# Early loading of the first expert's weights at the end of the mixer phase, with the sync queue's expert loop split into helpers and started at expert 1

A Trainium2 kernel in raw Bass, reviewed for correctness before it was run.

## The reference

~~~python
import math
import jax, jax.numpy as jnp
from jax import lax
import numpy as np
D_MODEL = 1024
BATCH = 1
SEQ = 2048
DEPTH = 1
D_MIX = D_MODEL
GLA_WIDTH = D_MIX // 2
GLA_HEADS = 4
GLA_DV = GLA_WIDTH // GLA_HEADS
GLA_DK = GLA_DV // 2
GLA_KW = GLA_HEADS * GLA_DK
GLA_GATE_RANK = 16
GLA_GATE_NORM = 16.0
SSD_WIDTH = D_MIX - GLA_WIDTH
SSD_HEADDIM = 64
SSD_HEADS = SSD_WIDTH // SSD_HEADDIM
SSD_GROUPS = 2
SSD_HPG = SSD_HEADS // SSD_GROUPS
SSD_STATE = 128
SSD_CONV = 4
SSD_CONV_CH = SSD_WIDTH + 2 * SSD_GROUPS * SSD_STATE
CHUNK = 64
IN_SPLITS = [GLA_KW, GLA_KW, GLA_WIDTH, GLA_WIDTH, GLA_GATE_RANK,
             SSD_WIDTH, SSD_CONV_CH, SSD_HEADS]
D_IN = sum(IN_SPLITS)
N_EXPERTS = 32
TOP_K = 4
D_FF = D_MODEL
SWIGLU_LIMIT = 7.0
SWIGLU_ALPHA = 1.702
EPS = 1e-6
GROUP_EPS = 1e-5
kernel_name = "hymba_gla_ssd_moe_block"
def rmsnorm(x, w, eps=EPS):
    xf = x.astype(jnp.float32)
    y = xf * lax.rsqrt(jnp.mean(xf * xf, axis=-1, keepdims=True) + eps)
    return (y * w.astype(jnp.float32)).astype(x.dtype)
def gla_chunked(q, k, v, log_a):
    bsz, seqlen, heads, _ = q.shape
    dv = v.shape[-1]
    n = seqlen // CHUNK
    def to_chunks(t):
        return jnp.moveaxis(t.reshape(bsz, n, CHUNK, heads, t.shape[-1]), 1, 0).transpose(0, 1, 3, 2, 4)
    bcum = jnp.cumsum(to_chunks(log_a), axis=3)
    mask = jnp.tril(jnp.ones((CHUNK, CHUNK), bool))[:, :, None]
    def step(state, inp):
        qc, kc, vc, bc = inp
        inter = jnp.einsum('bhcd,bhdv->bhcv', qc * jnp.exp(bc), state)
        diff = bc[:, :, :, None, :] - bc[:, :, None, :, :]
        decay = jnp.where(mask, jnp.exp(jnp.where(mask, diff, 0.0)), 0.0)
        scores = jnp.einsum('bhid,bhjd,bhijd->bhij', qc, kc, decay)
        intra = jnp.einsum('bhij,bhjv->bhiv', scores, vc)
        b_last = bc[:, :, -1, :]
        state = state * jnp.exp(b_last)[..., None] + jnp.einsum(
            'bhcd,bhcv->bhdv', kc * jnp.exp(b_last[:, :, None, :] - bc), vc)
        return state, inter + intra
    s0 = jnp.zeros((bsz, heads, q.shape[-1], dv), jnp.float32)
    _, o = lax.scan(step, s0, (to_chunks(q), to_chunks(k), to_chunks(v), bcum))
    return o.transpose(1, 0, 3, 2, 4).reshape(bsz, seqlen, heads, dv)
def ssd_chunked(x, dt, a_neg, bm, cm):
    bsz, seqlen = x.shape[:2]
    n = seqlen // CHUNK
    def to_chunks(t):
        return jnp.moveaxis(t.reshape(bsz, n, CHUNK, *t.shape[2:]), 1, 0)
    acum = jnp.cumsum(to_chunks(dt * a_neg), axis=2)
    mask = jnp.tril(jnp.ones((CHUNK, CHUNK), bool))[None, :, :, None, None]
    def step(state, inp):
        xc, dtc, ac, bc, cc = inp
        seg = ac[:, :, None] - ac[:, None, :]
        lmat = jnp.where(mask, jnp.exp(jnp.where(mask, seg, 0.0)), 0.0)
        cb = jnp.einsum('bign,bjgn->bijg', cc, bc)
        intra = jnp.einsum('bijg,bijgh,bjghp->bighp', cb, lmat, xc * dtc[..., None])
        inter = jnp.einsum('bign,bghpn->bighp', cc, state) * jnp.exp(ac)[..., None]
        a_last = ac[:, -1]
        wgt = jnp.exp(a_last[:, None] - ac) * dtc
        state = state * jnp.exp(a_last)[..., None, None] + jnp.einsum(
            'bjgn,bjgh,bjghp->bghpn', bc, wgt, xc)
        return state, intra + inter
    s0 = jnp.zeros((bsz, SSD_GROUPS, SSD_HPG, SSD_HEADDIM, SSD_STATE), jnp.float32)
    _, y = lax.scan(step, s0, (to_chunks(x), to_chunks(dt), acum, to_chunks(bm), to_chunks(cm)))
    return jnp.moveaxis(y, 0, 1).reshape(x.shape)
def moe_ffn(h, router_w, router_b, w_gate, b_gate, w_up, b_up, w_down, b_down):
    bsz, seqlen, d = h.shape
    hf = h.reshape(-1, d)
    t = hf.shape[0]
    logits = hf.astype(jnp.float32) @ router_w.astype(jnp.float32) + router_b.astype(jnp.float32)
    top_vals, top_idx = lax.top_k(logits, TOP_K)
    gates = jax.nn.softmax(top_vals, axis=-1)
    flat_e = top_idx.reshape(-1)
    order = jnp.argsort(flat_e)
    tok = order // TOP_K
    sorted_e = flat_e[order]
    group_sizes = jnp.bincount(flat_e, length=N_EXPERTS).astype(jnp.int32)
    xs = hf[tok]
    gate = lax.ragged_dot(xs, w_gate, group_sizes) + b_gate[sorted_e]
    up = lax.ragged_dot(xs, w_up, group_sizes) + b_up[sorted_e]
    gate = jnp.minimum(gate, SWIGLU_LIMIT)
    up = jnp.clip(up, -SWIGLU_LIMIT, SWIGLU_LIMIT)
    act = (up + 1.0) * (gate * jax.nn.sigmoid(SWIGLU_ALPHA * gate))
    out = lax.ragged_dot(act, w_down, group_sizes) + b_down[sorted_e]
    wsel = gates.reshape(-1)[order].astype(out.dtype)
    y = jnp.zeros((t, d), out.dtype).at[tok].add(out * wsel[:, None])
    return y.reshape(bsz, seqlen, d).astype(h.dtype)
def setup_inputs(seed: int = 0) -> dict:
    key = jax.random.key(seed)
    ks = jax.random.split(key, 24)
    f32 = jnp.float32
    def nrm(k, shape, fan_in):
        return jax.random.normal(k, shape, f32) * (fan_in ** -0.5)
    def gain(k, shape):
        return 1.0 + 0.02 * jax.random.normal(k, shape, f32)
    dt = jnp.exp(jax.random.uniform(ks[9], (DEPTH, SSD_HEADS), f32, math.log(1e-3), math.log(1e-1)))
    return {
        "x": jax.random.normal(ks[0], (BATCH, SEQ, D_MODEL), f32),
        "norm_mix_w": gain(ks[1], (DEPTH, D_MODEL)),
        "w_in": nrm(ks[2], (DEPTH, D_MODEL, D_IN), D_MODEL),
        "gla_w_alpha_up": nrm(ks[3], (DEPTH, GLA_GATE_RANK, GLA_KW), GLA_GATE_RANK),
        "gla_b_alpha": 0.1 * jax.random.normal(ks[4], (DEPTH, GLA_KW), f32) + 2.0,
        "gla_norm_w": gain(ks[5], (DEPTH, GLA_WIDTH)),
        "ssd_conv_w": nrm(ks[6], (DEPTH, SSD_CONV, SSD_CONV_CH), SSD_CONV),
        "ssd_conv_b": 0.02 * jax.random.normal(ks[7], (DEPTH, SSD_CONV_CH), f32),
        "ssd_dt_bias": dt + jnp.log(-jnp.expm1(-dt)),
        "ssd_A_log": jnp.log(jax.random.uniform(ks[10], (DEPTH, SSD_HEADS), f32, 1.0, 16.0)),
        "ssd_D": gain(ks[11], (DEPTH, SSD_HEADS)),
        "ssd_norm_w": gain(ks[12], (DEPTH, SSD_WIDTH)),
        "w_out": nrm(ks[13], (DEPTH, D_MIX, D_MODEL), D_MIX),
        "norm_ffn_w": gain(ks[14], (DEPTH, D_MODEL)),
        "router_w": nrm(ks[15], (DEPTH, D_MODEL, N_EXPERTS), D_MODEL),
        "router_b": 0.01 * jax.random.normal(ks[16], (DEPTH, N_EXPERTS), f32),
        "moe_w_gate": nrm(ks[17], (DEPTH, N_EXPERTS, D_MODEL, D_FF), D_MODEL),
        "moe_b_gate": 0.02 * jax.random.normal(ks[18], (DEPTH, N_EXPERTS, D_FF), f32),
        "moe_w_up": nrm(ks[19], (DEPTH, N_EXPERTS, D_MODEL, D_FF), D_MODEL),
        "moe_b_up": 0.02 * jax.random.normal(ks[20], (DEPTH, N_EXPERTS, D_FF), f32),
        "moe_w_down": nrm(ks[21], (DEPTH, N_EXPERTS, D_FF, D_MODEL), D_FF),
        "moe_b_down": 0.02 * jax.random.normal(ks[22], (DEPTH, N_EXPERTS, D_MODEL), f32),
        "final_norm_w": gain(ks[23], (D_MODEL,)),
    }
def reference(x, norm_mix_w, w_in, gla_w_alpha_up, gla_b_alpha, gla_norm_w, ssd_conv_w, ssd_conv_b,
              ssd_dt_bias, ssd_A_log, ssd_D, ssd_norm_w, w_out, norm_ffn_w, router_w, router_b,
              moe_w_gate, moe_b_gate, moe_w_up, moe_b_up, moe_w_down, moe_b_down, final_norm_w):
    bsz, seqlen, _ = x.shape
    f32 = jnp.float32
    split_pts = list(np.cumsum(IN_SPLITS)[:-1])
    for l in range(DEPTH):
        h = rmsnorm(x, norm_mix_w[l])
        proj = h @ w_in[l]
        q, k, v, g, a_low, z, xbc, dt_raw = jnp.split(proj, split_pts, axis=-1)
        qh = q.astype(f32).reshape(bsz, seqlen, GLA_HEADS, GLA_DK) * (GLA_DK ** -0.5)
        kh = k.astype(f32).reshape(bsz, seqlen, GLA_HEADS, GLA_DK)
        vh = v.astype(f32).reshape(bsz, seqlen, GLA_HEADS, GLA_DV)
        log_a = jax.nn.log_sigmoid((a_low @ gla_w_alpha_up[l] + gla_b_alpha[l]).astype(f32)) / GLA_GATE_NORM
        o = gla_chunked(qh, kh, vh, log_a.reshape(bsz, seqlen, GLA_HEADS, GLA_DK))
        o = o * lax.rsqrt(jnp.mean(o * o, axis=-1, keepdims=True) + GROUP_EPS)
        gla_out = o.reshape(bsz, seqlen, GLA_WIDTH) * gla_norm_w[l].astype(f32) * jax.nn.silu(g.astype(f32))
        conv = lax.conv_general_dilated(
            xbc, ssd_conv_w[l][:, None, :], window_strides=(1,), padding=[(SSD_CONV - 1, 0)],
            dimension_numbers=('NWC', 'WIO', 'NWC'), feature_group_count=SSD_CONV_CH)
        xbc_act = jax.nn.silu((conv + ssd_conv_b[l]).astype(f32))
        xs, bm, cm = jnp.split(xbc_act, [SSD_WIDTH, SSD_WIDTH + SSD_GROUPS * SSD_STATE], axis=-1)
        xs = xs.reshape(bsz, seqlen, SSD_GROUPS, SSD_HPG, SSD_HEADDIM)
        bm = bm.reshape(bsz, seqlen, SSD_GROUPS, SSD_STATE)
        cm = cm.reshape(bsz, seqlen, SSD_GROUPS, SSD_STATE)
        dt = jax.nn.softplus(dt_raw.astype(f32) + ssd_dt_bias[l].astype(f32))
        dt = dt.reshape(bsz, seqlen, SSD_GROUPS, SSD_HPG)
        a_neg = -jnp.exp(ssd_A_log[l].astype(f32)).reshape(SSD_GROUPS, SSD_HPG)
        y = ssd_chunked(xs, dt, a_neg, bm, cm)
        y = y + ssd_D[l].astype(f32).reshape(SSD_GROUPS, SSD_HPG)[..., None] * xs
        y = y.reshape(bsz, seqlen, SSD_WIDTH) * jax.nn.silu(z.astype(f32))
        yg = y.reshape(bsz, seqlen, SSD_GROUPS, SSD_WIDTH // SSD_GROUPS)
        yg = yg * lax.rsqrt(jnp.mean(yg * yg, axis=-1, keepdims=True) + GROUP_EPS)
        ssd_out = yg.reshape(bsz, seqlen, SSD_WIDTH) * ssd_norm_w[l].astype(f32)
        mixed = jnp.concatenate([gla_out, ssd_out], axis=-1).astype(x.dtype)
        x = x + mixed @ w_out[l]
        h2 = rmsnorm(x, norm_ffn_w[l])
        x = x + moe_ffn(h2, router_w[l], router_b[l], moe_w_gate[l], moe_b_gate[l],
                        moe_w_up[l], moe_b_up[l], moe_w_down[l], moe_b_down[l])
    return rmsnorm(x, final_norm_w)
_drawn_inputs = setup_inputs
def setup_inputs(seed=0):
    import zlib
    import numpy as np
    out = dict(_drawn_inputs(seed))
    spreads = {}
    factors = {'gla_norm_w': 2.925,
     'moe_b_gate': 7.698,
     'moe_b_up': 8.0,
     'moe_b_down': 7.262,
     'final_norm_w': 2.91}
    for name, (base, spread) in spreads.items():
        noise = np.random.default_rng([zlib.crc32(name.encode()), seed]).standard_normal(out[name].shape)
        drawn = base * np.exp(spread * noise) if base else spread * noise
        out[name] = __import__('jax').numpy.asarray(drawn.astype(out[name].dtype))
    for name, factor in factors.items():
        out[name] = (out[name] * factor).astype(out[name].dtype)
    return out
~~~

## The kernel before

This version passed the check below.

Parts that the change does not touch are left out, as marked.

~~~python
from contextlib import ExitStack
import numpy as np
import concourse.bass as bass
from concourse import mybir
ALU = mybir.AluOpType
ACT = mybir.ActivationFunctionType
F32 = mybir.dt.float32
I32 = mybir.dt.int32
U32 = mybir.dt.uint32
BF16 = mybir.dt.bfloat16
F32R = mybir.dt.float32r
P = 128
D = 1024
KD = D // P
SEQ = 2048
TILES = SEQ // P
HALF = 512
KW = 256
GW = 512
GH, DK, DV = 4, 64, 128
RANK = 16
SW = 512
SH, SHD, SG, NST = 8, 64, 2, 128
HPG = SH // SG
CH = 1024
TAPS = 4
DIN = 3096
O_QK, O_V, O_G, O_A, O_Z, O_XS, O_BC, O_DT = 0, 512, 1024, 1536, 1552, 2064, 2576, 3088
E = 32
TOPK = 4
F = 1024
LIMIT, ALPHA = 7.0, 1.702
EPS, GEPS = 1e-6, 1e-5
GATE_NORM = 16.0
SLOTS = E * SEQ
BIG = 3.0e38
RING = 4
UNITS = 8
ACTS_AT = 3
ESAT = 1.0e18
N_COLUMNS = (4 + TAPS) * KD
SHARED = [(0, KW), (KW, SH), (KW + SH, SH), (KW + 2 * SH, SH), (KW + 3 * SH, E)]
N_SHARED = KW + 3 * SH + E
STEPS = {
# ... lines 45 to 54 left out
    "act_ssd": ["xT", "nexp", "nln", "sig", "e16", "tok", "elt", "sq", "lnv", "rstd"],
    "dve_ssd": ["carry", "c0", "c1", "c2", "c3", "sat", "act", "cbm", "m", "xdt", "xw", "y0", "y1",
                "yd", "y2", "y", "dec", "state", "mixed"],
    "act_gz": ["nexp", "nln", "sig"],
# ... lines 59 to 66 left out
MSTEPS = {
# ... lines 68 to 70 left out
    "pe_tx": ["x0", "x1"],
    "pe_dn": ["c0", "c1", "c2", "c3"],
    "act_hi": [f"u{i}" for i in range(8)],
    "dve_lo": [f"u{i}" for i in range(8)],
    "act_xhi": ["x0", "x1"],
    "dve_xlo": ["x0", "x1"],
    "dve_tab": ["tabm", "tabb"],
    "dve_xT": ["x0", "x1"],
    "dve_a0": ["g", "gm", "u", "um", "p", "a"],
    "dve_a1": ["g", "gm", "u", "um", "p", "a"],
    "act_s": ["s0", "s1"],
    "act_aT": ["a0", "a1"],
    "dve_y": ["y0", "y1"],
    "act_y": ["y"],
}
def build(nc, x, columns, shared, w_in, gla_w_alpha_up, w_out, router_w, moe_w_gate, moe_b_gate, moe_w_up, moe_b_up, moe_w_down, moe_b_down, final_norm_w, out):
    with ExitStack() as ctx:
        def sb(name, shape, dt=F32):
            return ctx.enter_context(nc.sbuf_tensor(name, [P] + shape, dt))
        def ps(name, cols=HALF):
            return ctx.enter_context(nc.psum_tensor(name, [P, cols], F32))
        def sem(name):
            return ctx.enter_context(nc.semaphore(name))
        xacc_d = nc.dram_tensor("xacc_d", [SEQ + P, D], F32, kind="Internal").ap()
        h2_d = nc.dram_tensor("h2_d", [SEQ + P, D], F32, kind="Internal").ap()
        tab_d = nc.dram_tensor("tab_d", [SLOTS, 2], I32, kind="Internal").ap()
        wbig = sb("wbig", [KD * DIN])
        win = wbig[:, :].rearrange("p (k n) -> p k n", k=KD)
        wg = wbig[:, 0:8192].rearrange("p (k n) -> p k n", k=KD)
        wu = wbig[:, 8192:16384].rearrange("p (k n) -> p k n", k=KD)
        wd = wbig[:, 16384:24576].rearrange("p (k n) -> p k n", k=KD)
        wo_t = sb("wo_t", [KD * D])
        wo = wo_t[:, :].rearrange("p (k n) -> p k n", k=KD)
        bg_b, bu_b, bd_b = (wo_t[:, i * D:(i + 1) * D] for i in range(3))
        ident = sb("ident", [P])
        mid2 = sb("mid2", [2])
# ... lines 107 to 119 left out
        nti = hot[:, 0:2, :].bitcast(I32)
        ends = hot[:, 2, :].bitcast(I32)
        MO = 3 * D
        tab = sb("tab", [2], I32)
# ... lines 124 to 134 left out
        with ExitStack() as phase_a:
            def pa(name, shape, dt=F32):
                return phase_a.enter_context(nc.sbuf_tensor(name, [P] + shape, dt))
# ... lines 138 to 165 left out
            xw = pa("xw", [SW])
            e16 = pa("e16", [2 * SH])
            yb, yd = qk, xdt
            sst = pa("sst", [SW])
            e1 = pa("e1", [KW]); e2 = pa("e2", [KW]); e3 = pa("e3", [KW])
            alT = e1
            zb, zl, la = e3, e2, e3
            eb = pa("eb", [2, 2])
            qT = pa("qT", [GH, P])
            kT = pa("kT", [2, P])
            sc = pa("sc", [GH, P])
            gst = pa("gst", [2, DV])
            gsp = pa("gsp", [2, DV])
            stg = pa("stg", [3 * GH])
            sts = pa("sts", [3 * SG])
            mixed = pa("mixed", [D])
            xres = pa("xres", [D])
            hp = pa("hp", [TOPK, E]); slotf = pa("slotf", [TOPK]); sloti = pa("sloti", [TOPK], I32)
            nt = hp
        whi = sb("whi", [RING, 2, 2, HALF], F32R)
        wlo = sb("wlo", [RING, 2, 2, HALF], F32R)
        xhi = sb("xhi", [KD, P], F32R)
        xlo = sb("xlo", [KD, P], F32R)
        fin = wbig[:, 0:TILES * D].rearrange("p (t d) -> p t d", t=TILES)
        squares = wbig[:, TILES * D:TILES * D + TILES * D // 2].bitcast(BF16).rearrange("p (t d) -> p t d", t=TILES)
        fst = wo_t[:, D:D + 3 * TILES]
        pp = [ps("pp0"), ps("pp1")]
        tp = ps("tp", 2 * HALF)
        seg = ps("seg", 2 * HALF)
        pg = ps("pg")
        pm = ps("pm")
        p_zz, p_cb = pm[:, 0:256], pm[:, 0:256]
        p_e16, p_eb = pm[:, 256:272], pm[:, 272:276]
        p_lg, p_pre, p_cnt, p_sm = pm[:, 288:320], pm[:, 320:352], pm[:, 352:384], pm[:, 384:408]
        S = {n: sem(n) for n in list(STEPS) + list(MSTEPS)}
        ALLSTEPS = {**STEPS, **MSTEPS}
        where = {f"{s}.{k}": (s, i) for s, ks in ALLSTEPS.items() for i, k in enumerate(ks)}
        turn = {s: 0 for s in ALLSTEPS}
        def done(inst, step):
            s, i = where[step]
            assert turn[s] % len(ALLSTEPS[s]) == i, (step, turn[s])
            turn[s] += 1
            inst.then_inc(S[s], 1)
        def after(eng, step, n):
            s, i = where[step]
            if isinstance(n, int) and n < 0:
                return
            first = len(MSTEPS[s]) if s in MSTEPS else 0
            eng.wait_ge(S[s], n * len(ALLSTEPS[s]) + (i + 1 + first))
        d_const = sem("d_const")
        d_win = {c: sem(f"d_win_{c}") for c in ("sm", "xs", "bc", "qk", "v", "g", "z")}
        d_wout = sem("d_wout")
        d_x, d_xres, d_x2, d_h2 = sem("d_x"), sem("d_xres"), sem("d_x2"), sem("d_h2")
        d_tabinit, d_spare, d_slots = sem("d_tabinit"), sem("d_spare"), sem("d_slots")
        setup_p, setup_v, setup_a = sem("setup_p"), sem("setup_v"), sem("setup_a")
        tiles_known = sem("tiles_known")
        d_gu = [[sem(f"d_gu{h}{c}") for c in range(4)] for h in range(2)]
        d_dn = [sem(f"d_dn{c}") for c in range(4)]
        d_bg, d_bu, d_bd = sem("d_bg"), sem("d_bu"), sem("d_bd")
        d_tab, d_gather, d_scatter = sem("d_tab"), sem("d_gather"), sem("d_scatter")
        moe_pool, gate_ran = sem("moe_pool"), sem("gate_ran")
        d_fin, d_fw, d_out = [sem(f"d_fin{c}") for c in range(4)], sem("d_fw"), sem("d_out")
        f_act, f_dve, f_cnt = sem("f_act"), sem("f_dve"), sem("f_cnt")
        block = ctx.enter_context(nc.Block())
        N_CONST = 4
        POOL_SETUP, DVE_SETUP, ACT_SETUP = 11, 15, 1
        def parameters_ready(eng):
            eng.wait_ge(d_const, 16 * N_CONST)
            eng.wait_ge(setup_p, POOL_SETUP)
            eng.wait_ge(setup_v, DVE_SETUP)
        def unit(i):
            h, c = i // 4, i % 4
            return wbig[:, 0:2 * KD * D].rearrange("p (m k n) -> p m k n", m=2, k=KD)[
                :, :, 2 * c:2 * c + 2, h * HALF:(h + 1) * HALF]
        def expert_loops(eng, tile):
            with eng.Fori(0, E) as e:
                first = eng.value_load(ends[0:1, bass.ds(e, 1)], min_val=0, max_val=E + 4 * TILES)
                last = eng.value_load(nti[0:1, 0, bass.ds(e, 1)], min_val=1, max_val=E + 4 * TILES)
                with eng.Fori(first, last) as g:
                    tile(e, g, first)
        @block.sync
        def _(sp):
            sp.dma_start(xin[:, :], x[0, 0:P, :]).then_inc(d_x, 16)
            small = [
                (cols[:, :], columns),
                (shr[:, :], shared[0].partition_broadcast(P)),
                (w_up[0:RANK, :], gla_w_alpha_up[0]),
                (rw[:, :, :], router_w[0].rearrange("(k p) e -> p k e", p=P)),
            ]
            assert len(small) == N_CONST
            for dst, src in small:
                sp.dma_start(dst, src).then_inc(d_const, 16)
            wv = w_in[0].rearrange("(k p) n -> p k n", p=P)
            sp.dma_start(win[:, :, O_A:O_A + RANK], wv[:, :, O_A:O_A + RANK]).then_inc(d_win["sm"], 16)
            sp.dma_start(win[:, :, O_DT:O_DT + SH], wv[:, :, O_DT:O_DT + SH]).then_inc(d_win["sm"], 16)
            for c, o in (("xs", O_XS), ("bc", O_BC), ("qk", O_QK), ("v", O_V), ("g", O_G), ("z", O_Z)):
                sp.dma_start(win[:, :, o:o + HALF], wv[:, :, o:o + HALF]).then_inc(d_win[c], 16)
            sp.dma_start(wo[:, :, :], w_out[0].rearrange("(k p) n -> p k n", p=P)).then_inc(d_wout, 16)
            def body(t, cur=True, lag=True, more=True):
                u = t - 1
                if cur and more:
                    after(sp, "pe_in.tx", t)
                    sp.dma_start(xin[:, :], x[0, bass.ds((t + 1) * P, P), :]).then_inc(d_x, 16)
                if lag:
                    if isinstance(u, int) and u == 0:
                        sp.wait_ge(d_spare, 32)
                    else:
                        sp.wait_ge(d_x2, u * 16)
                        after(sp, "act_out.h2", u - 1)
                    sp.dma_start(xres[:, :], x[0, bass.ds(u * P, P), :]).then_inc(d_xres, 16)
                    after(sp, "dve_out.x2b", u)
                    sp.dma_start(xacc_d[bass.ds(u * P, P), :], xres[:, :]).then_inc(d_x2, 16)
                    after(sp, "act_out.h2", u)
                    sp.dma_start(h2_d[bass.ds(u * P, P), :], mixed[:, :]).then_inc(d_h2, 16)
            body(0, lag=False)
            body(1)
            with sp.Fori(2, TILES - 1) as t:
                body(t)
            body(TILES - 1, more=False)
            after(sp, "pe_in.z", TILES - 1)
            body(TILES, cur=False)
            sp.wait_ge(tiles_known, 1)
            after(sp, "pe_out.op1", TILES - 1)
            with sp.Fori(0, E) as e:
                n = sp.value_load(ends[0:1, bass.ds(e, 1)], min_val=0, max_val=E + 4 * TILES)
                gv = moe_w_gate[0, bass.ds(e, 1)].rearrange("e (k p) f -> p (e k) f", p=P)
                uv = moe_w_up[0, bass.ds(e, 1)].rearrange("e (k p) f -> p (e k) f", p=P)
                dv = moe_w_down[0, bass.ds(e, 1)].rearrange("e (k p) f -> p (e k) f", p=P)
                for h in range(2):
                    fs = slice(h * HALF, (h + 1) * HALF)
                    for c in range(4):
                        k2 = slice(2 * c, 2 * c + 2)
                        after(sp, f"dve_lo.u{4 * h + c}", n - 1)
                        sp.dma_start(wg[:, k2, fs], gv[:, k2, fs]).then_inc(d_gu[h][c], 16)
                        sp.dma_start(wu[:, k2, fs], uv[:, k2, fs]).then_inc(d_gu[h][c], 16)
                after(sp, "dve_a1.g", n - 1)
                sp.dma_start(bg_b, moe_b_gate[0, bass.ds(e, 1), :].to_broadcast([P, F])).then_inc(d_bg, 16)
                after(sp, "dve_a1.u", n - 1)
                sp.dma_start(bu_b, moe_b_up[0, bass.ds(e, 1), :].to_broadcast([P, F])).then_inc(d_bu, 16)
                for c in range(4):
                    k2 = slice(2 * c, 2 * c + 2)
                    after(sp, f"pe_dn.c{c}", n - 1)
                    sp.dma_start(wd[:, k2, :], dv[:, k2, :]).then_inc(d_dn[c], 16)
                after(sp, "dve_y.y1", n - 1)
                sp.dma_start(bd_b, moe_b_down[0, bass.ds(e, 1), :].to_broadcast([P, D])).then_inc(d_bd, 16)
            n = sp.value_load(nti[0:1, 0, E - 1:E], min_val=1, max_val=E + 4 * TILES)
            after(sp, "pe_dn.c3", n - 1)
            after(sp, "dve_y.y1", n - 1)
            sp.dma_start(wo_t[:, 0:D], final_norm_w.partition_broadcast(P)).then_inc(d_fw, 16)
            sp.wait_ge(d_scatter, n * 16 + 16)
            for c in range(4):
                sp.dma_start(fin[:, 4 * c:4 * c + 4, :],
                             xacc_d[4 * c * P:4 * (c + 1) * P, :].rearrange("(t p) d -> p t d", p=P)).then_inc(d_fin[c], 16)
            for t in range(TILES):
                sp.wait_ge(f_dve, t + 1)
                sp.dma_start(out[0, t * P:(t + 1) * P, :], fin[:, t, :]).then_inc(d_out, 16)
            sp.wait_ge(d_out, 16 * TILES)
        @block.gpsimd
        def _(pool):
            def made(inst):
                inst.then_inc(setup_p, 1)
            made(pool.memset(ones[:, :], 1.0))
            made(pool.memset(ident[:, :], 0.0))
            made(pool.memset(m_le[:, :], 1.0))
            made(pool.memset(m_gt[:, :], 1.0))
            made(pool.memset(mid2[:, :], 1.0))
            pool.memset(gate_op[:, :], 0.0).then_inc(gate_ran, 1)
            made(pool.iota(iot[:, 0:E], pattern=[[1, E]], base=0, channel_multiplier=0))
            made(pool.iota(iot[:, E:E + 1], pattern=[[0, 1]], base=0, channel_multiplier=1))
            pool.wait_ge(setup_p, 7)
            made(pool.affine_select(out=ident[:, :], in_=ident[:, :], compare_op=ALU.not_equal, fill=1.0,
                                    base=0, pattern=[[-1, P]], channel_multiplier=1))
            made(pool.affine_select(out=m_le[:, :], in_=m_le[:, :], compare_op=ALU.is_ge, fill=0.0,
                                    base=0, pattern=[[1, P]], channel_multiplier=-1))
            made(pool.affine_select(out=m_gt[:, :], in_=m_gt[:, :], compare_op=ALU.is_ge, fill=0.0,
                                    base=-1, pattern=[[-1, P]], channel_multiplier=1))
            made(pool.affine_select(out=mid2[:, 0:1], in_=mid2[:, 0:1], compare_op=ALU.is_ge, fill=0.0,
                                    base=P // 2 - 1, pattern=[[0, 1]], channel_multiplier=-1))
            tini = ramp[:, :, :].rearrange("p a b -> p (a b)").bitcast(I32).rearrange("p (s two) -> p s two", two=2)
            pool.memset(tini, 0).then_inc(moe_pool, 1)
            pool.wait_ge(moe_pool, 1)
            pool.iota(tini[:, :, 0], pattern=[[0, 4], [1, P]], base=SEQ, channel_multiplier=0).then_inc(moe_pool, 1)
            pool.memset(xres[:, :], 0.0).then_inc(moe_pool, 1)
            pool.wait_ge(moe_pool, 3)
            pool.dma_start(tab_d.rearrange("(p s) two -> p (s two)", p=P),
                           tini.rearrange("p s two -> p (s two)")).then_inc(d_tabinit, 16)
            pool.dma_start(xacc_d[SEQ:SEQ + P, :], xres[:, :]).then_inc(d_spare, 16)
            pool.dma_start(h2_d[SEQ:SEQ + P, :], xres[:, :]).then_inc(d_spare, 16)
            pool.wait_ge(d_tabinit, 16)
            def own_wait(n):
# ... lines 356 to 358 left out
            def slots(u):
# ... lines 360 to 362 left out
                for k in range(TOPK):
                    pool.indirect_dma_start(
                        out=tab_d, out_offset=bass.IndirectOffsetOnAxis(ap=sloti[:, k:k + 1].bitcast(U32), axis=0),
                        in_=pair[:, k, :].bitcast(I32), in_offset=None).then_inc(d_slots, 16)
            with pool.Fori(0, TILES) as u:
                slots(u)
            pool.wait_ge(d_slots, 16 * TOPK * TILES)
# ... lines 370 to 373 left out
            def fetch(g, row):
                after(pool, "dve_tab.tabm", g - 1)
                own_wait(3 * g + TILES)
                pool.dma_start(tab[:, :], tab_d[bass.ds(row, P), :]).then_inc(d_tab, 16)
                pool.wait_ge(d_tab, g * 16 + 16)
                after(pool, "pe_tx.x1", g - 1)
                own_wait(3 * g + (TILES + 1))
                pool.indirect_dma_start(
                    out=xg, out_offset=None, in_=h2_d,
                    in_offset=bass.IndirectOffsetOnAxis(ap=tab[:, 0:1].bitcast(U32), axis=0)).then_inc(d_gather, 16)
            def add_rows(g):
                after(pool, "act_y.y", g - 1)
                after(pool, "dve_tab.tabb", g - 1)
                own_wait(3 * g + (TILES + 2))
                pool.indirect_dma_start(
                    out=xacc_d, out_offset=bass.IndirectOffsetOnAxis(ap=tabb[:, 0:1].bitcast(U32), axis=0),
                    in_=yout, in_offset=None, compute_op=ALU.add).then_inc(d_scatter, 16)
            def tile(e, g, first):
# ... lines 392 to 395 left out
            expert_loops(pool, tile)
            n = pool.value_load(nti[0:1, 0, E - 1:E], min_val=1, max_val=E + 4 * TILES)
            fetch(n, 0)
            add_rows(n)
        @block.scalar
        def _(act):
# ... lines 402 to 414 left out
            def copy(dst, src, step):
                done(act.activation(dst, src, ACT.Copy), step)
            def body(t, cur=True, lag=True, more=True):
                u = t - 1
                if cur:
                    after(act, "dve_dt.dtb", t)
                    done(act.activation(dtl[:, :], dt0[:, :], ACT.Abs), "act_dt.abs")
# ... lines 422 to 435 left out
                if lag:
# ... lines 437 to 440 left out
                    done(act.activation(mixed[:, :], xres[:, :], ACT.Copy, scale=sto[:, 2:3]), "act_out.h2")
                if cur:
                    after(act, "pe_in.qk", t)
                    after(act, "dve_ssd.mixed", t - 1)
# ... lines 445 to 470 left out
                    done(act.activation(e3[:, :], pg[:, KW:], ACT.Exp, scale=1.0 / GATE_NORM), "act_gla.e3")
                if cur:
                    after(act, "pe_gla.tqk", t)
                    q4 = qT[:, :, :].rearrange("p (b h) i -> p b h i", h=2)
                    for h in range(2):
                        r = slice(h * DK, (h + 1) * DK)
                        act.activation(q4[r, :, h, :], tp[r, 0:2 * P].rearrange("p (b i) -> p b i", b=2), ACT.Copy)
                    copy(kT[:, :, :], tp[:, 2 * P:4 * P].rearrange("p (b i) -> p b i", b=2), "act_gla.qkT")
                if lag:
                    after(act, "dve_rt.neg", u)
                    done(act.activation(ex[:, :], top[:, 0:TOPK], ACT.Exp, bias=neg[:, 0:1],
                                        accum_out=exs[:, 0:1]), "act_rt.exp")
                if cur:
                    after(act, "pe_ssd.tact", t)
                    copy(tok[:, :], tp[:, 0:SW + SG * NST], "act_ssd.tok")
# ... lines 486 to 518 left out
            body(1)
            with act.Fori(2, TILES - 1) as t:
                body(t)
            body(TILES - 1, more=False)
            body(TILES, cur=False)
            for s in ("act_s", "act_aT", "act_hi", "act_xhi"):
                act.drain().then_inc(S[s], len(MSTEPS[s]))
            act.wait_ge(tiles_known, 1)
            act.wait_ge(d_x2, 16 * TILES)
            act.wait_ge(d_h2, 16 * TILES)
            act.wait_ge(d_slots, 16 * TOPK * TILES)
            def weights_hi(e, g, units):
                for i in units:
                    act.wait_ge(d_gu[i // 4][i % 4], e * 32 + 32)
                    after(act, f"pe_gu{1 - i // 4}.c{i % 4}", g - 1 if i < RING else g)
                    done(act.activation(whi[:, i % RING], unit(i), ACT.Copy), f"act_hi.u{i}")
# ... lines 535 to 540 left out
            def weigh(g):
                after(act, "dve_y.y1", g)
                done(act.activation(yout, yout, ACT.Copy, scale=tabb[:, 1:2].bitcast(F32)), "act_y.y")
            rows_hi(0)
# ... lines 545 to 559 left out
            expert_loops(act, tile)
            n = act.value_load(nti[0:1, 0, E - 1:E], min_val=1, max_val=E + 4 * TILES)
            weigh(n - 1)
            for t in range(TILES):
# ... lines 564 to 566 left out
                if t % 4 == 3:
                    c = slice(t - 3, t + 1)
                    act.wait_ge(f_act, t + 1 + 2 * (t // 4))
                    act.activation(fst[:, TILES:][:, c], fst[:, c], ACT.Ln, bias=epsx[:, 0:1], scale=1.0 / D).then_inc(f_act, 1)
# ... lines 571 to 573 left out
        def _(dve):
# ... lines 575 to 600 left out
            def heads(ap8, n, w):
                return ap8.unsqueeze(2).to_broadcast([P, n, w])
            def over(ap, n):
                return ap.unsqueeze(1).to_broadcast([P, n, ap.shape[-1]])
            def v3(ap, n):
                return ap.rearrange("p (n w) -> p n w", n=n)
            def body(t, cur=True, lag=True):
                u = t - 1
                if cur:
                    after(dve, "pe_in.tx", t)
                    after(dve, "pe_in.z", t - 1)
# ... lines 612 to 615 left out
                if lag:
                    after(dve, "act_gla.rstd", u)
                    after(dve, "dve_gz.gz", u)
                    if not (isinstance(u, int) and u == 0):
                        dve.wait_ge(d_h2, u * 16)
                        after(dve, "pe_out.th2", u - 1)
                    for h in range(GH):
                        hs = slice(h * DV, (h + 1) * DV)
                        i = dve.scalar_tensor_tensor(out=mixed[:, hs], in0=pg[:, hs], scalar=stg[:, 8 + h:9 + h],
                                                     in1=gz[:, 0, hs], op0=ALU.mult, op1=ALU.mult)
                    done(i, "dve_gla.mixed")
                    after(dve, "act_ssd.rstd", u)
                    for g in range(SG):
                        gs = slice(g * 256, (g + 1) * 256)
                        i = dve.tensor_scalar(mixed[:, GW + g * 256:GW + (g + 1) * 256], yb[:, gs],
                                              sts[:, 4 + g:5 + g], None, ALU.mult)
                    done(i, "dve_ssd.mixed")
                if cur:
                    after(dve, "pe_in.small", t)
                    done(dve.tensor_copy(al[:, :], p_sm[:, 0:RANK]), "dve_dt.al")
# ... lines 636 to 645 left out
                    after(dve, "dve_dt.dta", t)
                    if isinstance(t, int) and t == 0:
                        dve.wait_ge(d_tabinit, 16)
                    after(dve, "pe_ssd.intra", t - 1)
                    tt(ramp[:, :, :], over(m_le[:, :], SH), heads(dta[:, :], SH, P), ALU.mult, "dve_dt.ramp")
                if lag:
# ... lines 652 to 656 left out
                    done(i, "dve_out.mT")
                if cur:
                    after(dve, "act_ssd.xT", t)
                    after(dve, "dve_ssd.carry", t)
# ... lines 661 to 673 left out
                if lag:
# ... lines 675 to 678 left out
                    tt(xres[:, HALF:D], pp[1][:, :], xres[:, HALF:D], ALU.add, "dve_out.x2b")
                if cur:
                    after(dve, "pe_gla.zz", t)
                    after(dve, "pe_gla.state", t - 1)
# ... lines 683 to 692 left out
                if lag:
# ... lines 694 to 697 left out
                    done(i, "dve_out.h2T")
                if cur:
                    after(dve, "act_gla.e3", t)
                    after(dve, "act_ev.qk", t)
# ... lines 702 to 705 left out
                    after(dve, "dve_gla.state", t - 1)
                    tt(gsp[:, :, :], gst[:, :, :], eb[:, :, 0:1].to_broadcast([P, 2, DV]), ALU.mult, "dve_gla.sp")
                if lag:
                    R = "dve_rt."
                    after(dve, "pe_out.lg", u)
                    tt(lg[:, :], p_lg, rb_b, ALU.add, R + "lg")
                    if not (isinstance(u, int) and u == 0):
                        dve.wait_ge(d_slots, u * (16 * TOPK))
                    after(dve, R + "lg", u)
                    done(dve.tensor_copy(pair[:, :, 0].bitcast(I32), tokf[:, :].to_broadcast([P, TOPK])), R + "tok")
                    done(dve.max(out=top[:, :], in_=lg[:, :]), R + "top")
                    after(dve, R + "top", u)
# ... lines 718 to 740 left out
                    done(dve.tensor_scalar(tokf[:, :], tokf[:, :], float(P), None, ALU.add), R + "tokn")
                if cur:
                    after(dve, "pe_gla.scores", t)
                    done(dve.scalar_tensor_tensor(out=sc[:, :, :], in0=v3(pg[:, :], GH), scalar=BIG,
# ... lines 745 to 752 left out
                    tt(r4, elt[:, :, :].rearrange("p (g h) i -> p g h i", g=SG),
                       cbm[:, :, :].unsqueeze(2).to_broadcast([P, SG, HPG, P]), ALU.mult, "dve_ssd.m")
                    after(dve, "act_ssd.tok", t)
                    tt(v3(xdt[:, :], SH), v3(tok[:, 0:SW], SH), heads(dt_[:, :], SH, SHD), ALU.mult, "dve_ssd.xdt")
                    after(dve, "dve_ssd.xdt", t)
                    tt(v3(xw[:, :], SH), v3(xdt[:, :], SH), elt[:, :, P - 1:P].to_broadcast([P, SH, SHD]), ALU.mult,
                       "dve_ssd.xw")
                    after(dve, "act_gz.sig", t)
# ... lines 761 to 764 left out
                    after(dve, "dve_ssd.y0", t)
                    tt(yb[:, :], seg[:, 0:HALF], yb[:, :], ALU.add, "dve_ssd.y1")
                    tt(v3(yd[:, :], SH), v3(tok[:, 0:SW], SH), heads(dd_b, SH, SHD), ALU.mult, "dve_ssd.yd")
                    after(dve, "dve_ssd.yd", t)
# ... lines 769 to 771 left out
                    tt(yb[:, :], yb[:, :], gz[:, 1, :], ALU.mult, "dve_ssd.y")
                    tt(gst[:, :, :], gst[:, :, :], eb[:, :, 1:2].to_broadcast([P, 2, DV]), ALU.mult, "dve_gla.dec")
                    after(dve, "dve_gla.dec", t)
                    after(dve, "pe_gla.state", t)
                    for b in range(2):
                        for h in range(2):
                            r = slice(h * DK, (h + 1) * DK)
                            c = b * 256 + h * DV
                            i = dve.tensor_tensor(gst[r, b, :], pp[0][r, c:c + DV], gst[r, b, :], ALU.add)
# ... lines 781 to 786 left out
            body(1)
            with dve.Fori(2, TILES) as t:
                body(t)
            body(TILES, cur=False)
            cnt_steps = [0]
            def step(inst):
# ... lines 793 to 804 left out
            step(dve.tensor_tensor(nt[:, 2, :], nt[:, 1, :], nt[:, 0, :], ALU.subtract))
            step(dve.tensor_copy(ends, nt[:, 2, :]))
            step(dve.tensor_copy(nti[:, 0, :], nt[:, 1, :]))
            for eng_wait in range(1):
                dve.drain().then_inc(tiles_known, 1)
            after(dve, "pe_out.op1", TILES - 1)
            for s in ("dve_tab", "dve_xT", "dve_a0", "dve_a1", "dve_lo", "dve_xlo"):
                dve.drain().then_inc(S[s], len(MSTEPS[s]))
            def rows_T(g):
                for b in range(2):
                    after(dve, f"pe_tx.x{b}", g)
                    after(dve, f"dve_xlo.x{b}", g - 1)
                    if b == 1:
                        after(dve, "dve_a1.a", g - 1)
                    tt(xraw[b].rearrange("p (k i) -> p k i", k=4), v3(tp[:, b * HALF:(b + 1) * HALF], 4),
                       heads(fw[:, 4 * b:4 * b + 4], 4, P), ALU.mult, f"dve_xT.x{b}")
            def rows_lo(g):
                for b in range(2):
                    kb = slice(4 * b, 4 * b + 4)
                    after(dve, f"act_xhi.x{b}", g)
                    tt(xlo[:, kb, :], xraw[b].rearrange("p (k i) -> p k i", k=4), xhi[:, kb, :].bitcast(F32),
                       ALU.subtract, f"dve_xlo.x{b}")
            def weights_lo(g, units):
                for i in units:
                    after(dve, f"act_hi.u{i}", g)
                    tt(wlo[:, i % RING], unit(i), whi[:, i % RING].bitcast(F32), ALU.subtract, f"dve_lo.u{i}")
            def add_bias(g):
                after(dve, "pe_dn.c3", g)
                tt(yout[:, 0:HALF], pg[:, :], bd_b[:, 0:HALF], ALU.add, "dve_y.y0")
                tt(yout[:, HALF:], pm[:, :], bd_b[:, HALF:], ALU.add, "dve_y.y1")
            rows_T(0)
            rows_lo(0)
            def tile(e, g, first):
# ... lines 838 to 843 left out
                for h in range(2):
                    hs = slice(h * HALF, (h + 1) * HALF)
                    pgate, pup = (pp[0][:, :], pp[1][:, :]) if h == 0 else (seg[:, 0:HALF], seg[:, HALF:])
                    A = f"dve_a{h}."
                    after(dve, f"pe_gu{h}.c3", g)
                    dve.wait_ge(d_bg, e * 16 + 16)
                    tt(gbuf, pgate, bg_b[:, hs], ALU.add, A + "g")
                    after(dve, A + "g", g)
                    done(dve.tensor_scalar(gbuf, gbuf, LIMIT, None, ALU.min), A + "gm")
                    if h == 0:
                        weights_lo(g, range(7, 8))
                    dve.wait_ge(d_bu, e * 16 + 16)
                    tt(ubuf, pup, bu_b[:, hs], ALU.add, A + "u")
                    after(dve, A + "u", g)
                    done(dve.tensor_scalar(ubuf, ubuf, LIMIT, -LIMIT, ALU.min, ALU.max), A + "um")
# ... lines 859 to 865 left out
                    if h == 0:
                        after(dve, "dve_tab.tabm", g)
                        dve.wait_ge(d_scatter, g * 16 + 16)
                        done(dve.tensor_copy(tabb[:, :], tabm[:, :]), "dve_tab.tabb")
                        dve.wait_ge(d_bd, e * 16 + 16)
                rows_T(g + 1)
                rows_lo(g + 1)
            expert_loops(dve, tile)
            n = dve.value_load(nti[0:1, 0, E - 1:E], min_val=1, max_val=E + 4 * TILES)
            add_bias(n - 1)
            dve.wait_ge(d_fw, 16)
# ... lines 877 to 881 left out
        def _(pe):
# ... lines 883 to 891 left out
            def chunk(t, name, bank, o):
                if isinstance(t, int) and t == 0:
                    pe.wait_ge(d_win[name], 16)
                done(project(pp[bank][:, :], win, o, HALF, hT), f"pe_in.{name}")
            def body(t, cur=True, lag=True):
                u = t - 1
                if cur:
                    after(pe, "act_norm.xn", t)
                    after(pe, "act_ssd.tok", t - 1)
                    transposes(8, lambda b: xin[:, b * P:(b + 1) * P], "pe_in.tx")
                    after(pe, "dve_hT.hT", t)
                    if isinstance(t, int) and t == 0:
                        pe.wait_ge(d_win["sm"], 32)
                    after(pe, "dve_ssd.cbm", t - 1)
# ... lines 906 to 909 left out
                if lag:
                    after(pe, "dve_gla.mixed", u)
                    after(pe, "dve_ssd.mixed", u)
                    after(pe, "dve_hT.hT" if cur else "act_ssd.tok", t if cur else u)
                    transposes(8, lambda b: mixed[:, b * P:(b + 1) * P], "pe_out.tm")
                if cur:
                    after(pe, "act_ev.z", t - 1)
                    chunk(t, "bc", 1, O_BC)
# ... lines 918 to 921 left out
                if lag:
                    after(pe, "dve_out.mT", u)
                    if isinstance(u, int) and u == 0:
                        pe.wait_ge(d_wout, 16)
                    after(pe, "act_ev.xs" if cur else "dve_gla.state", t if cur else u)
                    done(project(pp[0][:, :], wo, 0, HALF, mT), "pe_out.op0")
                if cur:
                    after(pe, "act_ssd.xT", t)
                    after(pe, "dve_dt.al", t)
                    i = pe.transpose(tp[0:RANK, 0:P], al[:, :], ident[:, :])
                    done(i, "pe_gla.ta")
                if lag:
                    after(pe, "act_ev.bc" if cur else "act_ev.z", t if cur else u)
                    done(project(pp[1][:, :], wo, HALF, HALF, mT), "pe_out.op1")
                if cur:
                    after(pe, "dve_out.x2a" if lag else "act_ev.xs", u if lag else t)
                    chunk(t, "qk", 0, O_QK)
# ... lines 939 to 953 left out
                if lag:
                    after(pe, "act_out.h2", u)
                    transposes(8, lambda b: mixed[:, b * P:(b + 1) * P], "pe_out.th2")
                if cur:
                    after(pe, "act_ev.qk", t)
                    chunk(t, "g", 0, O_G)
# ... lines 960 to 1036 left out
            for s in ("pe_gu0", "pe_gu1", "pe_ta", "pe_tx", "pe_dn"):
                pe.drain().then_inc(S[s], len(MSTEPS[s]))
            def rows(g, b):
                if b == 0:
                    pe.wait_ge(d_gather, g * 16 + 16)
                for k in range(4):
                    kk = 4 * b + k
# ... lines 1044 to 1052 left out
            def tile(e, g, first):
# ... lines 1054 to 1076 left out
                for k in range(KD):
# ... lines 1078 to 1083 left out
                    if k % 2 == 0:
                        pe.wait_ge(d_dn[k // 2], e * 16 + 16)
                    pe.matmul(pg[:, :], actT[:, k, :], wd[:, k, 0:HALF], start=(k == 0), stop=(k == KD - 1))
                    i = pe.matmul(pm[:, :], actT[:, k, :], wd[:, k, HALF:], start=(k == 0), stop=(k == KD - 1))
# ... lines 1088 to 1090 left out
_INS = ["x", "columns", "shared", "w_in", "gla_w_alpha_up", "w_out", "router_w", "moe_w_gate", "moe_b_gate",
        "moe_w_up", "moe_b_up", "moe_w_down", "moe_b_down", "final_norm_w"]
def kernel(**inputs):
# ... lines 1094 to 1105 left out
    for name in _INS:
        a = _np.ascontiguousarray(inputs[name])
        arrays[f"in_{name}"] = a
        args.append(nc.dram_tensor(f"in_{name}", a.shape, _mybir.dt.from_np(a.dtype), kind="ExternalInput").ap())
    args.append(nc.dram_tensor("out_0", (1, SEQ, D), _mybir.dt.float32, kind="ExternalOutput").ap())
# ... lines 1111 to 1114 left out
~~~

## The change

The change hides the first expert's weight traffic behind the tail of the mixer phase. Once the last input projection has read `win`, the sync queue loads half 0 of expert 0's gate and up weights, then half 1 after the last tile's stores. Expert 0's biases and down weights follow after the tile counts are known, with the down weights held until the first row gather has landed. The loop then runs experts 1 to 31 through the same helpers, and `after` now emits the primed wait for step -1 of the MoE semaphores.

~~~diff
--- before.py
+++ after.py
@@ -207,9 +207,9 @@
             turn[s] += 1
             inst.then_inc(S[s], 1)
         def after(eng, step, n):
             s, i = where[step]
-            if isinstance(n, int) and n < 0:
+            if isinstance(n, int) and n < 0 and s not in MSTEPS:
                 return
             first = len(MSTEPS[s]) if s in MSTEPS else 0
             eng.wait_ge(S[s], n * len(ALLSTEPS[s]) + (i + 1 + first))
         d_const = sem("d_const")
@@ -260,8 +260,31 @@
             sp.dma_start(win[:, :, O_DT:O_DT + SH], wv[:, :, O_DT:O_DT + SH]).then_inc(d_win["sm"], 16)
             for c, o in (("xs", O_XS), ("bc", O_BC), ("qk", O_QK), ("v", O_V), ("g", O_G), ("z", O_Z)):
                 sp.dma_start(win[:, :, o:o + HALF], wv[:, :, o:o + HALF]).then_inc(d_win[c], 16)
             sp.dma_start(wo[:, :, :], w_out[0].rearrange("(k p) n -> p k n", p=P)).then_inc(d_wout, 16)
+            def gate_up(e, n, h):
+                gv = moe_w_gate[0, bass.ds(e, 1)].rearrange("e (k p) f -> p (e k) f", p=P)
+                uv = moe_w_up[0, bass.ds(e, 1)].rearrange("e (k p) f -> p (e k) f", p=P)
+                fs = slice(h * HALF, (h + 1) * HALF)
+                for c in range(4):
+                    k2 = slice(2 * c, 2 * c + 2)
+                    if not isinstance(n, int):
+                        after(sp, f"dve_lo.u{4 * h + c}", n - 1)
+                    sp.dma_start(wg[:, k2, fs], gv[:, k2, fs]).then_inc(d_gu[h][c], 16)
+                    sp.dma_start(wu[:, k2, fs], uv[:, k2, fs]).then_inc(d_gu[h][c], 16)
+            def gate_up_biases(e, n):
+                after(sp, "dve_a1.g", n - 1)
+                sp.dma_start(bg_b, moe_b_gate[0, bass.ds(e, 1), :].to_broadcast([P, F])).then_inc(d_bg, 16)
+                after(sp, "dve_a1.u", n - 1)
+                sp.dma_start(bu_b, moe_b_up[0, bass.ds(e, 1), :].to_broadcast([P, F])).then_inc(d_bu, 16)
+            def down(e, n):
+                dv = moe_w_down[0, bass.ds(e, 1)].rearrange("e (k p) f -> p (e k) f", p=P)
+                for c in range(4):
+                    k2 = slice(2 * c, 2 * c + 2)
+                    after(sp, f"pe_dn.c{c}", n - 1)
+                    sp.dma_start(wd[:, k2, :], dv[:, k2, :]).then_inc(d_dn[c], 16)
+                after(sp, "dve_y.y1", n - 1)
+                sp.dma_start(bd_b, moe_b_down[0, bass.ds(e, 1), :].to_broadcast([P, D])).then_inc(d_bd, 16)
             def body(t, cur=True, lag=True, more=True):
                 u = t - 1
                 if cur and more:
                     after(sp, "pe_in.tx", t)
@@ -272,8 +295,10 @@
                     else:
                         sp.wait_ge(d_x2, u * 16)
                         after(sp, "act_out.h2", u - 1)
                     sp.dma_start(xres[:, :], x[0, bass.ds(u * P, P), :]).then_inc(d_xres, 16)
+                    if not cur:
+                        gate_up(0, 0, 0)
                     after(sp, "dve_out.x2b", u)
                     sp.dma_start(xacc_d[bass.ds(u * P, P), :], xres[:, :]).then_inc(d_x2, 16)
                     after(sp, "act_out.h2", u)
                     sp.dma_start(h2_d[bass.ds(u * P, P), :], mixed[:, :]).then_inc(d_h2, 16)
@@ -283,32 +308,20 @@
                 body(t)
             body(TILES - 1, more=False)
             after(sp, "pe_in.z", TILES - 1)
             body(TILES, cur=False)
+            gate_up(0, 0, 1)
             sp.wait_ge(tiles_known, 1)
             after(sp, "pe_out.op1", TILES - 1)
-            with sp.Fori(0, E) as e:
-                n = sp.value_load(ends[0:1, bass.ds(e, 1)], min_val=0, max_val=E + 4 * TILES)
-                gv = moe_w_gate[0, bass.ds(e, 1)].rearrange("e (k p) f -> p (e k) f", p=P)
-                uv = moe_w_up[0, bass.ds(e, 1)].rearrange("e (k p) f -> p (e k) f", p=P)
-                dv = moe_w_down[0, bass.ds(e, 1)].rearrange("e (k p) f -> p (e k) f", p=P)
-                for h in range(2):
-                    fs = slice(h * HALF, (h + 1) * HALF)
-                    for c in range(4):
-                        k2 = slice(2 * c, 2 * c + 2)
-                        after(sp, f"dve_lo.u{4 * h + c}", n - 1)
-                        sp.dma_start(wg[:, k2, fs], gv[:, k2, fs]).then_inc(d_gu[h][c], 16)
-                        sp.dma_start(wu[:, k2, fs], uv[:, k2, fs]).then_inc(d_gu[h][c], 16)
-                after(sp, "dve_a1.g", n - 1)
-                sp.dma_start(bg_b, moe_b_gate[0, bass.ds(e, 1), :].to_broadcast([P, F])).then_inc(d_bg, 16)
-                after(sp, "dve_a1.u", n - 1)
-                sp.dma_start(bu_b, moe_b_up[0, bass.ds(e, 1), :].to_broadcast([P, F])).then_inc(d_bu, 16)
-                for c in range(4):
-                    k2 = slice(2 * c, 2 * c + 2)
-                    after(sp, f"pe_dn.c{c}", n - 1)
-                    sp.dma_start(wd[:, k2, :], dv[:, k2, :]).then_inc(d_dn[c], 16)
-                after(sp, "dve_y.y1", n - 1)
-                sp.dma_start(bd_b, moe_b_down[0, bass.ds(e, 1), :].to_broadcast([P, D])).then_inc(d_bd, 16)
+            gate_up_biases(0, 0)
+            sp.wait_ge(d_gather, 16)
+            down(0, 0)
+            with sp.Fori(1, E) as e:
+                n = sp.value_load(ends[0:1, bass.ds(e, 1)], min_val=1, max_val=E + 4 * TILES)
+                gate_up(e, n, 0)
+                gate_up(e, n, 1)
+                gate_up_biases(e, n)
+                down(e, n)
             n = sp.value_load(nti[0:1, 0, E - 1:E], min_val=1, max_val=E + 4 * TILES)
             after(sp, "pe_dn.c3", n - 1)
             after(sp, "dve_y.y1", n - 1)
             sp.dma_start(wo_t[:, 0:D], final_norm_w.partition_broadcast(P)).then_inc(d_fw, 16)
~~~

## The check

The check is the build for the chip, then a run in the instruction-level simulator with its race detector on. The run must end, and the outputs must be finite and agree with the reference within bounds. The ways it can end:

A. it passes
B. a data race: two accesses to the same memory (SBUF, PSUM or DRAM) that nothing orders, a PSUM bank conflict among them
C. a semaphore race: a wait that different increments can meet, or an increment or clear that is not ordered with a wait and can change what the wait sees
D. deadlock or hang: instructions wait on each other for ever, whether the build finds the cycle, the simulator stops, or the run times out
E. NaN or inf turns up in an output or on the way
F. wrong values: finite, but they differ from the reference by more than the check allows
G. a read of memory that was never written or still holds another tile's data, or an access out of bounds
H. the build refuses the kernel: no space, an operand or instruction that the hardware rules do not allow, or a check of the builder such as low-precision accumulation
I. the chip stops the program with an error

## The review, before the run

**`wbig`: new weights over `win`.** This is the riskiest place. `gate_up(0, 0, 0)` writes `wg` and `wu` (columns 0 to 16383), which alias `win` (columns 0 to 24767), and it waits for nothing itself.
- The order comes from `after(sp, "pe_in.z", TILES - 1)` just before `body(TILES, cur=False)`. That is safe only if z is the last projection from `win`.
- DVE guards its rewrite of `hT` with `after(dve, "pe_in.z", t - 1)`, so z is the last reader of `hT`. Every `win` projection shown takes `hT`.
- The Trainium skill's "TensorE: Matmul & The Clock Gate" page says matmuls complete in program order, so z's increment covers the earlier projections.
- `body(TILES)` projects only from `wo`, which lives in `wo_t`.
- The original `win` loads are closed by PE's `d_win` waits at tile 0, so write after write is ordered too.

**`wo_t`: biases over `w_out`.** `gate_up_biases(0, 0)` still follows `tiles_known` and `after(sp, "pe_out.op1", TILES - 1)`. Safe.

**The edited `after`.** For an MSTEPS name and n = -1 the value is -len + i + 1 + len = i + 1.
- The biases wait for `dve_a1` >= 1 and >= 3; the DVE drain adds 6.
- `down(0, 0)` waits for `pe_dn` >= 1 to 4; the PE drain adds 4.
- These equal what the old loop computed with a register n = 0.
- Calls that used to be skipped now wait. `rows_T(0)` needs `dve_xlo` >= 1 and 2 and `dve_a1` >= 6, all drained by DVE just above it.
- Hidden lines of `rows_hi(0)` and PE's `rows(0, b)` may gain similar waits. Each engine issues its drains before its MoE work, so no cycle appears unless one names `dve_y` or `act_y`, which no drain primes. Those buffers are unrelated to row transposes.

**`dve_y.y1` at -1.** It needs 2, and no drain supplies it. The add_bias/weigh/add_rows chain runs one step behind: `add_rows(g)` uses step g-1 and the final scatter wait is n*16+16. So tile 0 must run an `add_bias(-1)` that supplies 2. The old code waited for the same 2 at the same place. The wait also keeps the `bd_b` load behind that dummy read. Without the `after` edit, it would have been dropped.

**`sp.wait_ge(d_gather, 16)`.** Gather 0 needs only drained `dve_tab` and `pe_tx` values, Pool's own waits and the table. It cannot follow `add_rows(0)`: that needs DVE's tile 0, which needs `rows_T(0)` and so gather 0. Hence it does not depend on `wd`. Gather 1 needs `pe_tx.x1` of tile 0, and PE passed `d_gather` >= 16 before that, so no later increment can help meet this wait.

**DMA counts.** Each `d_gu[h][c]` gets 32 for expert 0 and 32 per later trip, against `e * 32 + 32`. `d_bg`, `d_bu`, `d_bd` and each `d_dn[c]` get 16 per expert. The prologue plus `Fori(1, E)` makes 32 rounds, none twice.

**Lost ordering through `d_gu`.** ACT used to inherit SP's `tiles_known` and `pe_out.op1` from it. `whi` and `wlo` reuse mixer-phase memory, so this matters.
- ACT waits itself for `tiles_known`, all of `d_x2`, `d_h2` and `d_slots`.
- `rows_hi(0)` runs first and follows `dve_xT`, hence `pe_tx`, hence gather 0. PE and Pool are past their mixer work by then.

**Later trips.** Register n keeps every `dve_lo`, `dve_a1`, `pe_dn` and `dve_y` wait. `min_val=1` for `ends[e]`, e >= 1, agrees with `min_val=1` already used on `nti` at e = 0.

**Shapes.** `bass.ds(0, 1)` with integers follows the existing `bass.ds(u * P, P)` at u = 0; the rearranged gate and up slices are still [128, 2, 512]. Arithmetic and dtypes do not change.

Least trust: the early write into `wbig`, guarded by the single wait on `pe_in.z`, with parts of PE's body not shown.

A 0.89, B 0.04, C 0.01, D 0.03, E 0.005, F 0.01, G 0.005, H 0.01, I 0.00

Forecast: A.

## The result

The version passed the check.

## Which parts matter

Each of these was run through the same check:

- the change without its part at lines 211 to 211 (from `if isinstance(n, int) and n < 0:`) of the kernel before: failed with a data race ("RaceCondition: Single-core race (core 0) / READ(wo_t) without proper synchronization with prior op WRITE(wo_t) that updates d_bd to 16, but this READ only waited on d_bd >= 0. The prior op is SDMA packets on HWDGE queue of SP (qSPDynamicHW) engines 0,1,2,3,4,5,6,7,8,9,10,11,12,13,14,15 (#99 on engine 0). / Prior Instruction I-166 :  SP DMACopy out=[dt.float32@wo_t_set+2048:[[8192, 128], [1, 1024]]] in=[dt.float32@in_moe_b_down_set:[[0, 128], [1, 1024]]] queue=qSPDynamicHW mode=Copy oob_is_err=True cce_op=AluOpType.bypass single_packet=False ant_dge_preco")
- the change without its part at lines 287 to 310 (from `sp.wait_ge(tiles_known, 1)`) of the kernel before: failed with a data race ("RaceCondition: Single-core race (core 0) / WRITE(wbig) without proper synchronization with prior op WRITE(wbig) that updates d_gu00 to 16, but this WRITE only waited on d_gu00 >= 0. Both are SDMA packets (numbered per (queue, engine) ring, over the whole run, in the order their producers registered them): prior is packets on HWDGE queue of SP (qSPDynamicHW) engines 0,1,2,3,4,5,6,7,8,9,10,11,12,13,14,15 (#75 on engine 0); current is packets on HWDGE queue of SP (qSPDynamicHW) engines 0,1,2,3,4,5,6,7,8,9,10,11,12,13,14,15 (#85 on engine 0): same ring (engi")

## Why

**The `bd_b` load behind the dummy bias add.** DVE's `add_bias(g)` reads `bd_b`, and the chain runs one step late. Step -1 therefore reads the buffer before the first `dve.wait_ge(d_bd, e * 16 + 16)`. That read is a dummy, but it is a real access.

What holds the expert 0 load behind it is `after(sp, "dve_y.y1", n - 1)` in `down(0, 0)`. The value is -1 * 2 + (1 + 1 + 2) = 2, and the drains of DVE and ACT do not list `dve_y`. The 2 therefore has to come from the two adds of step -1.

The old loop emitted this wait because `n` was a register. The prologue passes the plain integer 0, and the old guard would have returned early at -1. The run without `and s not in MSTEPS` shows that slip. It failed with a read of `wo_t` that "only waited on d_bd >= 0" against a write at `wo_t_set+2048`, which is where `bd_b` starts. The tool text as printed, which is cut off, does not name the reader; step -1 of `add_bias` is the access that fits.

**Expert 0 loaded once only.** `with sp.Fori(1, E) as e:` hands experts 1 to 31 to the loop, and the prologue does expert 0. Each `d_gu[h][c]` then gets 32 per expert against `e * 32 + 32`.

With the loop part left out, the old loop starts at 0 and loads half 0 of expert 0 a second time. Its wait on `dve_lo.u0` at -1 asks for 1, which DVE's drain supplies, so it says nothing of the early load still in flight. The tool reported two writes of `wbig` with only `d_gu00 >= 0` between them.

The ring numbers agree, counting SP's DMAs from 0:
- Setup takes #0 to #13 and `body(0)` takes #14.
- `body(1)` takes #15 to #18, thirteen loop trips of four take #19 to #70, and `body(TILES - 1)` takes #71 to #73.
- The last `xres` load is #74, so `gate_up(0, 0, 0)` starts at #75, the prior write named.
- Its eight loads and the two stores end at #84. #85 is then the first load of the restored loop.

The same count gives #99 for `bd_b` in the other run. The two writes of `wbig` sat on one ring and were still a race. The Trainium skill's "DMA: Bandwidth & Descriptors" says that a shared engine or queue does not order two writes; the completion semaphore does.

**Weights over `win`.** `gate_up(0, 0, 0)` skips its own wait through `if not isinstance(n, int):`. The order against PE's reads comes from `after(sp, "pe_in.z", TILES - 1)` just before `body(TILES, cur=False)`. Moving the early load ahead of that line could overwrite `win` under a projection (not run).

**The widened waits.** The edit to `after` also adds waits to `rows_T(0)`; the wait in `rows_lo(0)` is at step 0 and was emitted before. The values of the added waits, such as `dve_a1.a` at -1 = 6, are supplied by drains that DVE issues first. The pass shows that no caller is left waiting for ever.

**Not settled.** No run removed the `pe_in.z` wait, and none removed `sp.wait_ge(d_gather, 16)` on its own. The latter may serve only to keep the first gather ahead of the down weights in time: nothing in the code shown makes `wd` depend on the gather for correctness.

## On a chip

A simulator pass does not show how much time the early loads save, and nothing shown measures it. On a chip, letting one `pe_in.z` increment stand for all earlier reads of `win` rests on the Trainium skill's "TensorE: Matmul & The Clock Gate", by which matmuls complete in program order.

## The review in hindsight

The forecast was right, and the deciding step was working out the -1 waits with numbers. The review found that `dve_y.y1` needs 2, that no drain supplies it, and that "The wait also keeps the `bd_b` load behind that dummy read. Without the `after` edit, it would have been dropped." The run without that edit failed on exactly this buffer.

It also counted "32 rounds, none twice", which is the property that the second run breaks.

It put least trust in the early write into `wbig` behind `pe_in.z`. The pass reported no race there, but no run removes that line, so whether it is needed was not tested. A small gap is that it checked the wait on `d_gather` for a cycle but did not ask whether correctness needs it.

## What to carry to other kernels

When the first trip of a loop is peeled off, a register index becomes a Python integer, and any helper that tests `isinstance(n, int)` may drop a wait that the loop used to emit. Recompute each wait of the peeled trip and find who supplies its value, dummy steps included. Check too that the remaining loop starts one later: a repeated load on the same ring, with no wait on the first load's completion, is still a race, and a wait met by a priming drain does not order it.
